# A change to a kernel

A Trainium2 kernel in Tile. Each change is traced through the code before it is run; then its result is given, and at the end why.

## The inputs

From the reference program:

~~~python
D_MODEL = 1024
BATCH = 1
SEQ = 512
DEPTH = 1
DEC_BATCH = 8
DEC_SEQ = 1
PAST_LEN = 1024
PAGE_SIZE = 128
MIX_WIDTH = D_MODEL
NSA_HEADS = 8
NSA_HEAD_DIM = 64
NSA_KV_GROUPS = 2
NSA_REP = NSA_HEADS // NSA_KV_GROUPS
NSA_WIDTH = NSA_HEADS * NSA_HEAD_DIM
CMP_BLOCK = 32
CMP_STRIDE = 16
CMP_RATIO = CMP_BLOCK // CMP_STRIDE
SLC_BLOCK = 64
SLC_TOPN = 16
WINDOW = 512
Q_BLOCK = 64
HGRN_HEADS = 4
HGRN_DK = 128
HGRN_DV = 128
HGRN_WIDTH = HGRN_HEADS * HGRN_DV
HGRN_CHUNK = 16
N_GROUPS = 4
EXPERTS_PER_GROUP = 4
N_EXPERTS = N_GROUPS * EXPERTS_PER_GROUP
EXPERT_TOPK = 2
D_EXPERT = 256
NORM_EPS = 1e-6
KV_COLS = NSA_KV_GROUPS * 2 * NSA_HEAD_DIM
NSA_GATE_COLS = 3 * NSA_HEADS
HGRN_QK_COLS = HGRN_HEADS * HGRN_DK
HGRN_V_COLS = HGRN_HEADS * HGRN_DV
IN_COLS = NSA_WIDTH + 3 * KV_COLS + NSA_GATE_COLS + 2 * HGRN_QK_COLS + 2 * HGRN_V_COLS
kernel_name = 'hymba_nsa_hgrn2_hmoe_step'
~~~

The reference program's inputs, by name, type and shape:

~~~text
x_prompt: float32 [1, 512, 1024]
x_sample: float32 [8, 1, 1024]
c_prompt: float32 [1, 1024]
c_sample: float32 [8, 1024]
cache_cmp_kv: float32 [1, 80, 128, 2, 2, 64]
cache_slc_kv: float32 [1, 80, 128, 2, 2, 64]
cache_win_kv: float32 [1, 8, 512, 2, 2, 64]
state_hgrn: float32 [1, 8, 4, 128, 128]
page_table: int32 [8, 8]
w_ada: float32 [1, 1024, 6144]
b_ada: float32 [1, 6144]
g_pre_mix: float32 [1, 1024]
g_post_mix: float32 [1, 1024]
g_pre_ffn: float32 [1, 1024]
g_post_ffn: float32 [1, 1024]
w_in: float32 [1, 1024, 3352]
w_phi1: float32 [1, 2, 32, 64, 64]
b_phi1: float32 [1, 2, 64]
w_phi2: float32 [1, 2, 64, 64]
g_nsa_out: float32 [1, 512]
hgrn_lb_logits: float32 [2, 512]
g_hgrn_out: float32 [1, 4, 128]
w_out: float32 [1, 1024, 1024]
w_route_group: float32 [1, 1024, 4]
b_route_group: float32 [1, 4]
w_route_expert: float32 [1, 1024, 16]
b_route_expert: float32 [1, 16]
w_exp_gate: float32 [1, 16, 1024, 256]
w_exp_up: float32 [1, 16, 1024, 256]
w_exp_down: float32 [1, 16, 256, 1024]
~~~

## The kernel

This version passes the check below. Parts that the changes do not touch are left out, as marked.

~~~python
import itertools
import math
import contextlib
from contextlib import ExitStack
import numpy as np
import concourse.bass as bass
import concourse.tile as tile
from concourse import mybir
from concourse.masks import make_identity
F32 = mybir.dt.float32
F32R = mybir.dt.float32r
BF = mybir.dt.bfloat16
# ... lines 13 to 17 left out
PSUM = bass.MemoryType.PSUM
DRAM = bass.MemoryType.DRAM
D = 1024
T = 520
NP = 512
# ... lines 23 to 29 left out
REUSE = "tile"
# ... lines 31 to 55 left out
ENG = "aadaaaaaddddddddddddddppppppddppppppaaaaddddadaappppaaaadpddppppppppaaaadaaadddddddddpppaaapadddddpddpppd"
ORD_W = "ffhhrlhhhlrfrgggaaaaalfagfllllglalaala"
ORD_M = "GLAESSTBKSSSSGLAEFLSSTBBBBKSSSSGLAEFLSSTBKSSSSGLAEFLSSTBKSSSSGLAEFLSSTBKSSGLAEFLSSTBKSSGLAEFLSSTBKGLAEFLSSTBKSSGLAEFLSSTKSSSSGLAEFLSSTKSSSSGLAEFLSSTKSSSSGLAEFLSSTKSSSSGLAEFLSSTKSSSSGLAEFLSSTKSSSSGLAEFLSSTKSSSSGLAEFLSSTKSSSSGLAEFLSSTKGLAEFLTK"
def body(tc, I, O):
    nc = tc.nc
    es = ExitStack()
    dve, act, pool, pe, sp = nc.vector, nc.scalar, nc.gpsimd, nc.tensor, nc.sync
    def stage():
        return es.enter_context(ExitStack())
    def open_pool(name, bufs, stack, side="left"):
        return stack.enter_context(tc.tile_pool(name=name, bufs=bufs, side=side, reuse_waits=REUSE))
    psum = []
    def banks(**bufs):
# ... lines 69 to 71 left out
        psum.append((st, st.enter_context(tc.tile_pool(name=f"ps{len(bufs)}", bufs=1, space=PSUM, reuse_waits=REUSE)), bufs))
# ... lines 73 to 80 left out
    def ps_t():
        return bank("pt", 512)
    def ps_o():
        return bank("po", 512)
    def ps_f():
# ... lines 86 to 89 left out
    def split(src, hi, lo, eng=None):
        act.activation(hi, src, AF.Copy)
        (eng or dve).tensor_tensor(lo, src, hi.bitcast(F32), op=ALU.subtract)
    def en(i):
        return {"d": dve, "p": pool}[ENG[i]]
    def copied(i, dst, src):
        if ENG[i] == "a":
            act.activation(dst, src, AF.Copy)
        else:
            en(i).tensor_copy(dst, src)
    def rsq(pl, ss, scale, out=None):
# ... lines 101 to 105 left out
        dve.tensor_scalar(x, ss, scale, EPS, op0=ALU.mult, op1=ALU.add)
# ... lines 107 to 118 left out
    def rstd(ss):
        act.activation(ss, ss, AF.Sqrt, scale=1.0 / D, bias=epst[0:ss.shape[0]])
# ... lines 121 to 136 left out
    def steps(g, n):
        for _ in range(n):
            if next(g, self_end) is self_end:
                return
            yield
    cst = open_pool("cst", 1, es)
    sm = open_pool("sm", 2, es)
    dr = es.enter_context(tc.tile_pool(name="dr", bufs=1, space=DRAM))
    H2 = dr.tile([T, D], F32, name="H2")
    Y = dr.tile([T, D], F32, name="Y")
    X1 = dr.tile([5, 128, D], F32, name="X1")
    MOD = dr.tile([2, 128, 512], F32, name="MOD")
    cT = cst.tile([128, KT, 32], F32, name="cT")
    sp.dma_start(cT, I["cT"])
    ident = cst.tile([128, 128], F32, name="ident")
    make_identity(nc, ident)
    ones = cst.tile([128, 128], F32, name="ones")
    pool.memset(ones, 1.0)
    triu = cst.tile([128, 128], F32, name="triu")
# ... lines 156 to 164 left out
    def paged(t, j0, n, src):
        with tc.manual_schedule(engines={sp.engine}):
            _, rs = nc.values_load_multi_w_load_instructions(
                ptab[0:1, j0:j0 + n], engines=[sp.engine], min_val=0, max_val=79,
                skip_runtime_bounds_check_because="page table entries are page numbers")
            for p in range(n):
                sp.dma_start(t[:, p], I[src][bass.ds(rs[p], 1)].rearrange("o p f -> p (o f)"))
# ... lines 172 to 185 stand in the diff
        lo, hi = slice(0, 64), slice(64, 128)
        if gq == 0:
            dve.scalar_tensor_tensor(mod[hi], mod[hi], 1.0, bg[hi, 1], op0=ALU.add, op1=ALU.mult)
        elif gq == 1:
            dve.tensor_tensor(mod[lo], mod[lo], bg[lo, 1], op=ALU.mult)
        else:
            dve.scalar_tensor_tensor(mod[lo], mod[lo], 1.0, bg[lo, 1], op0=ALU.add, op1=ALU.mult)
            dve.tensor_tensor(mod[hi], mod[hi], bg[hi, 1], op=ALU.mult)
        if gq:
            sp.dma_start(MOD[gq - 1], mod)
    s_nsa = stage()
    nsa_ = open_pool("nsa_", 1, s_nsa, "right")
    mixT = [None] * 4 + [nsa_.tile([128, T], F32, name=f"mixT{f}") for f in range(4, 8)]
    msn = nsa_.tile([128, 8, 32], F32, name="msn")
# ... lines 200 to 206 stand in the diff
    mslot = [lambda dt, *shp, c=c: mx_.tile([128, *shp], dt, name=f"mh{c}") for c in range(4)]
    s_nb = stage()
    nso = open_pool("nso", 1, s_nb, "right")
    kvn = nso.tile([128, 2, 8], F32, name="kvn")
    qn = nso.tile([128, 4, 8], F32, name="qn")
    VN = nso.tile([8, 2, 128], F32, name="VN")
    gfn = nso.tile([24, 8], F32, name="gfn")
    at1 = open_pool("at1", 1, s_nb, "right")
# ... lines 215 to 217 left out
    def gelu2(x, u):
# ... lines 219 to 221 left out
        act.activation(u, u, AF.Tanh, scale=C1)
# ... lines 223 to 226 left out
    sp.dma_start(w1c, I["wphi"])
    w2c = pc_.tile([64, 2, 64], F32, name="w2c")
    sp.dma_start(w2c, I["wphi2"])
    b1c = pc_.tile([64, 2], F32, name="b1c")
    sp.dma_start(b1c, I["b1"])
    cw = open_pool("cw", 1, s_cw)
    cq = open_pool("cq", 2, s_cw)
    def sample_compress():
        cgs = []
        def load():
            cg = cq.tile([128, 8, 2, 8, 16], F32, name="cg", bufs=NCG)
            paged(cg.rearrange("p b k s c -> p b (k s c)"), 8 * len(cgs), 8, "cc")
            cgs.append(cg)
        for b in range(8):
# ... lines 241 to 243 left out
            p = (ps_f if b % 2 and b < FIRST else ps_o)()
# ... lines 245 to 252 left out
            for k in range(2):
                act.activation(Bs[:, k, :, 0:64].rearrange("p g (b n) -> p g b n", n=8), vw[64:128, k], AF.Copy)
# ... lines 255 to 259 left out
            p2 = ps_t()
# ... lines 261 to 265 left out
            act.activation(KCS[:, b, :], p2[:, 0:64], AF.Copy, scale=0.5)
            act.activation(VCS[pb2:pb2 + 64, b // 2, :], p2[pb2:pb2 + 64, 64:192], AF.Copy, scale=0.5)
# ... lines 268 to 270 left out
    hhi = hp.tile([128, KT, T], F32R, name="hhi")
    hlo = hp.tile([128, KT, T], F32R, name="hlo")
    mod0 = p0.tile([128, 512], F32, name="mod0")
    ssx = p0.tile([128, 5], F32, name="ssx")
    xnT = p0.tile([128, KT, T], F32, name="xnT")
    modT = p0.tile([128, 4, 4, 32], F32, name="modT")
    wr0 = pc_.tile([128, KT, 128], F32, name="wr0")
    junk = p0.tile([128, D], BF, name="junk")
    act.dma_start(ptab, I["pt"])
# ... lines 280 to 285 stand in the diff
        act.dma_start(xin, I["xp"][t] if t < 4 else I["xs"])
        act.activation(junk[:n], xin, AF.Square, accum_out=ssx[:n, t:t + 1])
        r = rsq(p0, ssx[:n, t:t + 1], 1.0 / D)
        dve.tensor_scalar(xin, xin, r, None, op0=ALU.mult)
        for kk in range(2):
            pt = ps_t()
            for k in range(4):
                pe.transpose(pt[:, 128 * k:128 * k + n], xin[:, (4 * kk + k) * 128:(4 * kk + k + 1) * 128], ident[:n, :n])
            src = pt.rearrange("p (k t) -> p k t", k=4)[:, :, 0:n]
            dst = xnT[:, 4 * kk:4 * kk + 4, t * 128:t * 128 + n]
            if kk:
                act.activation(dst, src, AF.Copy)
# ... lines 298 to 303 left out
    was = itertools.cycle([lambda c=c: mslot[c](F32, D) for c in range(4)] + [lambda: p0.tile([128, D], F32, name="wa", bufs=1)] * NWA)
    samples = sample_compress()
    play(ORD_A, x=all_normed(), a=ada(0, lambda: next(was)(), lambda: ps_mm()[:, 0], mod0), s=steps(samples, ORD_A.count("s")))
# ... lines 307 to 309 left out
    pt = ps_t()
    for c in range(4):
        pe.transpose(pt[:, 128 * c:128 * c + 128], mod0[:, 128 * c:128 * c + 128], ident)
    act.activation(modT, pt.rearrange("p (c q r) -> p c q r", c=4, q=4), AF.Copy)
    x = xnT[:, :, NP:T]
# ... lines 315 to 318 left out
    split(x, hhi[:, :, NP:T], hlo[:, :, NP:T])
    for k in range(KT):
        sh, g1 = (modT[:, k % 4, q + k // 4, 8:9] for q in (0, 2))
        x = xnT[:, k, 0:NP]
        act.activation(hhi[:, k, 0:NP], x, AF.Identity, scale=g1, bias=sh)
        (pool if k in POOLK else dve).tensor_scalar(x, x, g1, sh, op0=ALU.mult, op1=ALU.add)
        dve.tensor_tensor(hlo[:, k, 0:NP], x, hhi[:, k, 0:NP].bitcast(F32), op=ALU.subtract)
    s0.close()
    wip = open_pool("wip", 2, s_h, "right")
    def proj(ft, q=sp):
# ... lines 329 to 343 left out
    KA, KC, KS, QS = [], [], [], []
# ... lines 345 to 347 left out
    for g in range(2):
        KA.append(nso.tile([128, 2, 32 + 2 * NP], F32R, name=f"ka{g}"))
        KC.append(KA[g][:, :, 0:32])
        KS.append(KA[g][:, :, 32:].rearrange("p q (k b n) -> p q b k n", k=4, b=2))
    SL = [2.0 ** -(h + 1) for h in range(8)]
    GT = nso.tile([128, 4, 3, 8], F32, name="GT")
    def nsa_kv(ft):
        br, kind = ft // 2, ft % 2
        o = wip.tile([128, T], F32, name="kvt")
        act.activation(v2(o), proj(ft, act), AF.Copy)
        sp.dma_start(O["kvT"][ft], o)
        if br == 0:
            for par in range(2):
                for g in range(2):
                    src = o[64 * g:64 * g + 64, 0:NP].rearrange("p (n s r) -> p r s n", s=8, r=2)[:, par]
                    pool.tensor_copy(cp[64 * par:64 * par + 64, kind, :, g, :], src)
        elif kind == 0:
            pool.tensor_copy(kvn[:, br - 1], o[:, NP:T])
            for g in range(2):
                a, b = slice(64 * g, 64 * g + 64), slice(64 - 64 * g, 128 - 64 * g)
                src, ks = o[a, 0:NP].rearrange("p (k n) -> p k n", k=4), KS[g]
                act.activation(ks[a, 0, br - 1], src, AF.Copy)
                act.activation(ks[b, 0, br - 1], src, AF.Copy)
                dve.tensor_tensor(ks[a, 1, br - 1], src, ks[a, 0, br - 1].bitcast(F32), op=ALU.subtract)
                dve.tensor_tensor(ks[b, 1, br - 1], src, ks[a, 0, br - 1].bitcast(F32), op=ALU.subtract)
        else:
            pt = ps_t()
            for t in range(4):
                pe.transpose(pt[:, 128 * t:128 * t + 128], o[:, 128 * t:128 * t + 128], ident)
            dve.tensor_copy(VT[:, :, br - 1, :], pt.rearrange("p (t c) -> p t c", t=4))
            pt = ps_t()
            pe.transpose(pt[0:8, 0:128], o[:, NP:T], ident)
            dve.tensor_copy(VN[:, br - 1, :], pt[0:8, 0:128])
    def nsa_q(ft):
        o = wip.tile([128, T], F32, name="kvt")
        act.activation(v2(o), proj(6 + ft, act), AF.Copy, scale=-0.125)
        pool.tensor_copy(qn[:, ft], o[:, NP:T])
        for par in range(2):
            h = 2 * ft + par
            a, b = slice(64 * par, 64 * par + 64), slice(64 - 64 * par, 128 - 64 * par)
            if h % 4 == 0:
                QS.append(nso.tile([128, 4, NP], F32R, name=f"qs{h // 4}"))
            qs = QS[h // 4][:, h % 4]
            act.activation(qs[a], o[a, 0:NP], AF.Copy, scale=1.0 / SL[h])
            dve.scalar_tensor_tensor(qs[b], o[a, 0:NP], 1.0 / SL[h], qs[a].bitcast(F32), op0=ALU.mult, op1=ALU.subtract)
    def nsa_gates():
# ... lines 394 to 404 left out
        gf = wip.tile([24, T], F32, name="kvt")
        act.activation(v2(gf), p[0:24, :, 0:260], AF.Sigmoid)
        pool.tensor_copy(gfn, gf[:, NP:T])
        pt = ps_t()
        for t in range(4):
            pe.transpose(pt[:, 32 * t:32 * t + 24], gf[:, 128 * t:128 * t + 128], ident[0:24, 0:24])
        dve.tensor_copy(GT, pt[:, 0:128].rearrange("p (t c) -> p t c", t=4)[:, :, 0:24].rearrange("p t (h b) -> p t b h", b=3))
    def prompt_compress():
# ... lines 413 to 421 left out
        act.activation(Bs, p4[64:128], AF.Copy)
# ... lines 423 to 430 left out
        act.activation(kcf, p2[0:64, 0:64], AF.Copy, scale=0.5)
        for g in range(2):
            src = kcf[:, 32 * g:32 * g + 32]
            for a in (slice(0, 64), slice(64, 128)):
                act.activation(KC[g][a, 0, :], src, AF.Copy)
# ... lines 436 to 440 left out
        for hh in range(4):
            a = slice(32 * hh, 32 * hh + 32)
# ... lines 443 to 452 left out
        prompt_compress()
        yield
        for ft in range(4):
            nsa_q(ft)
            yield
    s_w1 = stage()
# ... lines 459 to 465 stand in the diff
    banks(pp=2, mm=1, pt=3, po=1)
    s_hg = stage()
    hgo = open_pool("hgo", 1, s_hg)
    hq = hgo.tile([128, 4, T], F32, name="hq")
    hl = hgo.tile([128, 4, T], F32, name="hl")
    hv = hgo.tile([128, 4, 512], F32, name="hv")
# ... lines 472 to 482 left out
    def proj_steps(ft, out):
# ... lines 484 to 490 left out
        for hf in range(2):
            c = slice(260 * hf, 260 * hf + 260)
# ... lines 493 to 500 left out
    def ahead(gens):
# ... lines 502 to 504 left out
        for g, after_ in zip(gens, gens[1:] + [None]):
            if after_ is not None:
                next(after_)
            yield from g
    def hgrn_raw():
        outs = [(14 + h, hl[:, h]) for h in range(4)] + [(10 + h, hq[:, h]) for h in range(4)] + [(18 + h, mixT[4 + h]) for h in range(4)]
        yield from ahead(proj_steps(*o) for o in outs)
    s_rw = stage()
    rw = open_pool("rw", 1, s_rw)
    tb0 = rw.tile([128, NP], F32, name="tb0")
    tc0 = rw.tile([128, 4, 32], F32, name="tc0")
    slt = rw.tile([128, 8], F32, name="slt")
    BIG = 3e34
    pool.iota(tb0, pattern=[[-1, NP]], base=384, channel_multiplier=1, allow_small_or_imprecise_dtypes=True)
    pool.affine_select(out=tb0, in_=tb0, compare_op=ALU.is_ge, fill=BIG, base=384, pattern=[[-1, NP]], channel_multiplier=1)
    pool.iota(tc0, pattern=[[128, 4], [-16, 32]], base=-31, channel_multiplier=1, allow_small_or_imprecise_dtypes=True)
    pool.affine_select(out=tc0, in_=tc0, compare_op=ALU.is_ge, fill=BIG, base=-31, pattern=[[128, 4], [-16, 32]], channel_multiplier=1)
    pool.memset(tc0[:, :, 31:32], BIG)
    for h in range(8):
        pool.memset(slt[:, h:h + 1], SL[h])
# ... lines 525 to 538 stand in the diff
        if ev[0] % 2:
            act.activation(dst, src, AF.Copy)
        else:
            dve.tensor_copy(dst, src)
# ... lines 543 to 549 stand in the diff
        qc = slice(128 * i, 128 * i + 128)
        for h in range(8):
            g = h // 4
            sv = ps_mm().rearrange("p b n -> p (b n)")
            if i == 3:
                sc = ps_t()[:, 0:32]
                outs = [sc, sv[:, 0:512], sv[:, 512:1024]]
# ... lines 557 to 567 left out
            P = rw.tile([128, 2, 4, 128], F32, name="P", bufs=2)
            jn = rw.tile([128, NP], BF, name="jn")
            for br in range(2):
                p = P[:, br, 0:i + 1]
                dve.tensor_tensor_reduce(out=p, in0=sb[:, br], in1=tb0[:, 384 - 128 * i:512].rearrange("p (k n) -> p k n", n=128),
                                         scale=SL[h], scalar=1e31, op0=ALU.add, op1=ALU.min, accum_out=M[:, 0, i, br, h:h + 1])
                if i + h + br == 0:
                    tc.keep_in_program_order(act.preload_act_table_set("natural_log_exp_and_others"))
                act.activation(jn[:, 0:128 * (i + 1)], p.rearrange("p k n -> p (k n)"), AF.Exp, scale=-1.0,
                               bias=M[:, 0, i, br, h:h + 1], accum_out=M[:, 1, i, br, h:h + 1])
            yield
        mc = rw.tile([128, 4, 8], F32, name="mc", bufs=2)
# ... lines 580 to 587 left out
        en(56 + i).tensor_tensor(x, x, mc[:, 0].unsqueeze(2).to_broadcast([128, 8, 32]), op=ALU.subtract)
        en(60 + i).tensor_tensor(x, x, slt.unsqueeze(2).to_broadcast([128, 8, 32]), op=ALU.mult)
        dve.tensor_tensor(m, m, r, op=ALU.add)
        dve.tensor_tensor(m, m, nsl.unsqueeze(1).to_broadcast([128, 2, 8]), op=ALU.mult)
        c3 = rw.tile([128, 3, 2, 8], F32, name="c3", bufs=2)
        cb_ = rw.tile([128, 2, 8], BF, name="cb_", bufs=2)
        for q in range(2):
            dve.tensor_copy(cb_, m)
            dve.tensor_copy(c3[:, q], cb_)
            dve.tensor_tensor(m, m, c3[:, q], op=ALU.subtract)
        dve.tensor_copy(c3[:, 2], m)
        act.activation(x, x, AF.Exp, scale=-1.0)
        tails.append((i, x, mc, c3))
        yield
# ... lines 602 to 610 stand in the diff
        dve.tensor_tensor(mc[:, 3], mc[:, 2], GT[:, i, 0], op=ALU.mult)
        en(64 + i).tensor_tensor(x, x, mc[:, 3].unsqueeze(2).to_broadcast([128, 8, 32]), op=ALU.mult)
        yield
        pt = ps_t()
        for g in range(2):
            pe.transpose(pt[:, 128 * g:128 * g + 128], x[:, 4 * g:4 * g + 4, :], ident)
        copied(68 + i, pcT[:, i], pt[:, 0:256].rearrange("p (g q) -> p g q", g=2))
        yield
    def all_rows():
        for i in range(4):
            yield from rows(i)
    def all_tails():
        for i in range(4):
            yield from tail(*tails[i])
# ... lines 625 to 632 left out
    sp.dma_start(ts, I["ts"])
    tw = sa.tile([128, 512], F16, name="tw")
    sp.dma_start(tw, I["tw"])
    tcs = sa.tile([128, 64], F32, name="tcs")
    sp.dma_start(tcs, I["tcs"])
    gm = sa.tile([128, 128], F32, name="gm")
    sp.dma_start(gm, I["gm"])
    jj = sa.tile([128, 2, 14], F32, name="jj")
    sp.dma_start(jj, I["jj"])
    s24 = sa.tile([24, 35], F32, name="s24")
    sp.dma_start(s24, I["s24"])
    def sample_attention():
        rg = sa.tile([24, 8, 3], F32, name="rg")
        dve.tensor_tensor(rg, gfn.unsqueeze(2).to_broadcast([24, 8, 3]), s24[:, 32:35].unsqueeze(1).to_broadcast([24, 8, 3]), op=ALU.mult)
        p = ps_t()
        for bb in range(4):
            pe.matmul(p[32 * bb:32 * bb + 32, 0:6], s24[:, 0:32],
                      rg.rearrange("p (r b) c -> p b r c", b=4)[:, bb], start=True, stop=True)
# ... lines 651 to 654 left out
        for h in range(8):
            a, d = slice(64 * (h % 2), 64 * (h % 2) + 64), slice(64 * (h // 4), 64 * (h // 4) + 64)
            act.activation(qb[d, :, h], qn[a, h // 2], AF.Copy, scale=-1.0)
        for b in range(8):
            sp.dma_start(VCS[64 * (b % 2) + 63:64 * (b % 2) + 64, b // 2, :], VN[b:b + 1, 0, :])
# ... lines 660 to 664 left out
        for r in range(2):
            p = ps_t()
            for bb in range(4):
                b = 4 * r + bb
                o = p[32 * bb:32 * bb + 32]
# ... lines 670 to 679 left out
        dve.tensor_tensor(pcs, pcs, mx[:, 1].unsqueeze(2).to_broadcast([128, 2, 64]), op=ALU.mult)
        p = ps_t()
# ... lines 682 to 688 left out
        dve.tensor_tensor(pen, s14, mx[:, 2].unsqueeze(2).to_broadcast([128, 2, 14]), op=ALU.is_equal)
        dve.tensor_tensor(pen, pen, jj, op=ALU.mult)
        dve.tensor_reduce(mx[:, 3], pen, axis=AX.X, op=ALU.max)
        dve.tensor_tensor(pen, jj, mx[:, 3].unsqueeze(2).to_broadcast([128, 2, 14]), op=ALU.is_equal)
        dve.tensor_scalar(pen, pen, -1e30, None, op0=ALU.mult)
        dve.tensor_tensor(pcd[:, :, 0], pcs, gs[:, :, 0:1].to_broadcast([128, 2, 64]), op=ALU.mult)
        for r in range(2):
            yield
            SLK, WNK, SLV, WNV = [], [], [], []
            for bb in range(4):
                b = 4 * r + bb
                t_ = mslot[bb](F32, 8, 128)
                paged(t_, 8 * b, 8, "csk")
                SLK.append(t_)
            for bb in range(4):
                b = 4 * r + bb
                w_ = sa.tile([128, 512], F32, name="wnp", bufs=4)
                sp.dma_start(w_, I["cw"][b, :, 0])
                act.activation(w_[:, 0:1], kvn[:, 1, b:b + 1], AF.Copy)
                WNK.append(w_)
            for bb in range(4):
                b = 4 * r + bb
# ... lines 711 to 716 left out
                sp.dma_start(vnr, VN[b:b + 1, 1, :])
                pool.tensor_copy(w_[0:1, 0:128], vnr)
                WNV.append(w_)
            yield
            P = sa.tile([128, 1025], F32, name="Ps", bufs=1)
            for q in range(2):
                S = ps_t()
                for bb in range(4):
                    pe.matmul(S[32 * bb:32 * bb + 32, :], qb[:, 4 * r + bb, :], SLK[bb][:, 4 * q:4 * q + 4, :], start=True, stop=True)
                dve.tensor_tensor(P[:, 512 * q:512 * q + 512], S, ts[:, 512 * q:512 * q + 512], op=ALU.add)
            W = ps_t()
            for bb in range(4):
                pe.matmul(W[32 * bb:32 * bb + 32], qb[:, 4 * r + bb, :], WNK[bb], start=True, stop=True)
            yield
            blk = P[:, 64:960].rearrange("p (j c) -> p j c", c=64)
            pool.tensor_tensor(blk, blk, pen[:, r].unsqueeze(2).to_broadcast([128, 14, 64]), op=ALU.add)
            pool.tensor_copy(P[:, 1024:1025], sn[:, r])
            m4 = sa.tile([128, 6], F32, name="m4", bufs=2)
            dve.tensor_reduce(m4[:, 0:1], P, axis=AX.X, op=ALU.max)
            Pw = sa.tile([128, 512], F32, name="Pw", bufs=1)
            dve.tensor_tensor_reduce(out=Pw, in0=W, in1=tw, scale=1.0, scalar=-1e30, op0=ALU.add, op1=ALU.max, accum_out=m4[:, 1:2])
            dve.tensor_scalar(m4[:, 0:2], m4[:, 0:2], -1.0, None, op0=ALU.mult)
            act.activation(P, P, AF.Exp, bias=m4[:, 0:1], accum_out=m4[:, 2:3])
# ... lines 740 to 743 left out
            pool.tensor_scalar(P, P, m4[:, 4:5], None, op0=ALU.mult)
            pool.tensor_scalar(Pw, Pw, m4[:, 5:6], None, op0=ALU.mult)
            pool.tensor_copy(pcd[:, r, 0, 63:64], P[:, 1024:1025])
            pool.tensor_copy(pcd[:, r, 1], pcd[:, r, 0])
            blocks = [P[:, 128 * j:128 * j + 128] for j in range(8)] + [Pw[:, 128 * j:128 * j + 128] for j in range(4)]
            blocks.append(pcd[:, r].rearrange("p a b -> p (a b)"))
            po = ps_o()
            for b0 in range(0, 13, 4):
                m = min(4, 13 - b0)
                yield
                pt = ps_t()
                for q in range(m):
                    pe.transpose(pt[:, 128 * q:128 * q + 128], blocks[b0 + q], ident)
                PTs = sa.tile([128, 4, 128], F32, name="PTs", bufs=2)
                act.activation(PTs[:, 0:m], pt[:, 0:128 * m].rearrange("p (b q) -> p b q", b=m), AF.Copy)
                yield
                for q in range(m):
                    j = b0 + q
                    for bb in range(4):
                        b = 4 * r + bb
                        bs = slice(32 * bb, 32 * bb + 32)
                        o = po[bs, 0:128]
                        if j < 8:
                            pe.matmul(o, PTs[:, q, bs], SLV[bb][:, j, :], start=(j == 0), stop=False)
                        elif j < 12:
                            pe.matmul(o, PTs[:, q, bs], WNV[bb][:, 128 * (j - 8):128 * (j - 8) + 128], start=False, stop=False)
                        else:
                            a = slice(64 * (b % 2), 64 * (b % 2) + 64)
# ... lines 772 to 774 left out
            act.activation(os_, po[:, 0:128], AF.Copy)
            pt = ps_t()
            pe.transpose(pt[:, 0:128], os_, ident)
            pv4 = pt[:, 0:128].rearrange("p (b w) -> p w b", b=4)
            for h in range(8):
                a, d = slice(64 * (h % 2), 64 * (h % 2) + 64), slice(64 * (h // 4), 64 * (h // 4) + 64)
# ... lines 781 to 784 left out
        ps = ps_t()
# ... lines 786 to 791 left out
    play(ORD_C, P=hgrn_raw(), r=all_rows(), t=all_tails(), s=sample_attention(), w=copy_windows())
# ... lines 793 to 796 left out
    hk = hmx.tile([128, 4, T], F32, name="hk")
    OC = hq[:, :, 0:NP].rearrange("p h (c v) -> p h c v", c=4)
# ... lines 799 to 805 left out
    def gated_raw():
        act.activation(hk, hl, AF.Sigmoid, scale=-1.0)
        act.activation(hl, hl, AF.Sigmoid)
        for h in range(4):
            pool.tensor_scalar(hk[:, h], hk[:, h], lbt[:, 5, h:h + 1], None, op0=ALU.mult)
            dve.tensor_scalar(hsn[:, 0, h], hl[:, h, NP:T], lbt[:, 5, h:h + 1], lbt[:, 4, h:h + 1], op0=ALU.mult, op1=ALU.add)
        yield
        act.activation(hq, hq, AF.Silu)
        for h in range(4):
            act.activation(mixT[4 + h], mixT[4 + h], AF.Silu)
# ... lines 816 to 822 stand in the diff
        yield
    def hgrn_values():
        kvs = [wip.tile([128, T], F32, name="kvt") for h in range(2)]
        def turned_values(h):
            o = kvs[h % 2]
            yield from proj_steps(22 + h, o)
            pt = ps_t()
# ... lines 830 to 838 stand in the diff
        return x.unsqueeze(3).to_broadcast([128, 4, n, 32])
    def mix(h):
        pt = ps_t()
        for c in range(4):
            pe.transpose(pt[:, 128 * c:128 * c + 128], hl[:, h, 128 * c:128 * c + 128], ident)
        lt = hmx.tile([128, 4, 128], F32, name="lt")
        copied(h, lt, pt.rearrange("p (c d) -> p c d", c=4))
        yield
        pb = ps_t()
# ... lines 848 to 850 left out
        copied(4 + h, B, pb.rearrange("p (c j t) -> p c j t", c=4, j=4))
# ... lines 852 to 854 left out
        en(8 + h).tensor_tensor(dl, B, bm.unsqueeze(3).to_broadcast([128, 4, 4, 32]), op=ALU.subtract)
        sx = sxs[h % 2]
        en(12 + h).tensor_tensor(sx[:, 0], be.unsqueeze(2).to_broadcast([128, 4, 4]), bm, op=ALU.subtract)
        copied(12 + h, sx[:, 1], bm)
        for j in range(3):
            en(12 + h).tensor_tensor(sx[:, 2 + j, :, 0:3 - j], bm[:, :, j + 1:4], bm[:, :, j:j + 1].to_broadcast([128, 4, 3 - j]), op=ALU.subtract)
        copied(12 + h, sx[:, 5, 0, :], be)
        e1 = hmx.tile([128, 4, 4, 32], F32, name="e1")
        act.activation(e1, dl, AF.Exp)
        act.activation(dl, dl, AF.Exp, scale=-1.0)
# ... lines 865 to 868 left out
        q4 = hq[:, h, 0:NP].rearrange("p (c j t) -> p c j t", c=4, j=4)
        k4 = hk[:, h, 0:NP].rearrange("p (c j t) -> p c j t", c=4, j=4)
        en(16 + h).tensor_tensor(diag, q4, e1, op=ALU.mult)
        KM = hmx.tile([128, 4, 4, 32], F32, name="KM")
        en(20 + h).tensor_tensor(KM, k4, dl, op=ALU.mult)
        ks_ = hmx.tile([128, 4, 4, 32], F32, name="kst")
        en(24 + h).tensor_tensor(ks_, KM, bc(sx[:, 0]), op=ALU.mult)
        for j in range(3):
            en(28 + h).tensor_tensor(qj[:, j, :, j + 1:4, :], diag[:, :, j + 1:4, :], bc(sx[:, 2 + j, :, 0:3 - j], 3 - j), op=ALU.mult)
        QE = hmx.tile([128, 4, 4, 32], F32, name="QE")
        en(32 + h).tensor_tensor(QE, diag, bc(sx[:, 1]), op=ALU.mult)
        yield
        pt = ps_t()
        for c in range(4):
            pe.transpose(pt[:, 128 * c:128 * c + 128], ks_[:, c], ident)
        KT_ = hmx.tile([128, 4, 128], F32, name="KTt")
        copied(36 + h, KT_, pt.rearrange("p (c d) -> p c d", c=4))
        pa = ps_t()
# ... lines 887 to 890 left out
        dve.tensor_tensor(AT, pa.rearrange("p (c t) -> p c t", c=4), triu.unsqueeze(1).to_broadcast([128, 4, 128]), op=ALU.mult)
        yield
        pk = ps_f()
        for c in range(4):
            pe.matmul(pk[:, 128 * c:128 * c + 128], KT_[:, c], hv[:, c, 128 * h:128 * h + 128], start=True, stop=True)
        S = hmx.tile([128, 4, 128], F32, name="S")
        copied(40 + h, S[:, 0], pk[:, 0:128])
        for c in range(1, 4):
            dve.scalar_tensor_tensor(S[:, c], S[:, c - 1], EB[:, c:c + 1], pk[:, 128 * c:128 * c + 128], op0=ALU.mult, op1=ALU.add)
        sp.dma_start(O["ph"][:, h], S[:, 3])
        yield
        po = ps_f()
        for c in range(4):
            o = po[:, 128 * c:128 * c + 128]
            pe.matmul(o, AT[:, c], hv[:, c, 128 * h:128 * h + 128], start=True, stop=(c == 0))
            if c:
                pe.matmul(o, QE[:, c], S[:, c - 1], start=False, stop=True)
        copied(44 + h, OC[:, h], po.rearrange("p (c v) -> p c v", c=4))
        sqj = hmx.tile([128, 4, 128], F32, name="dl")
        en(48 + h).tensor_tensor(sqj, OC[:, h], OC[:, h], op=ALU.mult)
        dve.tensor_reduce(ssq[:, h], sqj, axis=AX.X, op=ALU.add)
        rh = rsq(hmx, ssq[:, h], 1.0 / 128)
        if ENG[52 + h] == "a":
            for c in range(4):
                act.activation(OC[:, h, c], OC[:, h, c], AF.Copy, scale=rh[:, c:c + 1])
        else:
            en(52 + h).tensor_tensor(OC[:, h], OC[:, h], rh.unsqueeze(2).to_broadcast([128, 4, 128]), op=ALU.mult)
        yield
        pt = ps_t()
        for c in range(4):
            pe.transpose(pt[:, 128 * c:128 * c + 128], OC[:, h, c, :], ident)
        dve.scalar_tensor_tensor(mixT[4 + h][:, 0:NP], pt, gh[:, h:h + 1], mixT[4 + h][:, 0:NP], op0=ALU.mult, op1=ALU.mult)
        yield
    mx4 = [mix(h) for h in range(4)]
    gens = dict(v=hgrn_values(), g=gated_raw(), **{"4567"[h]: mx4[h] for h in range(4)})
    for c in ORD_D:
        next(gens[c], None)
    drained({c: gens[c] for c in "vg"})
    s_h.close()
# ... lines 930 to 935 stand in the diff
    def attn(i):
        qc = slice(128 * i, 128 * i + 128)
        a = slice(32 * i, 32 * i + 6)
        ob = ps_o()
        last = []
        for h in range(8):
            o = ob[64 * (h % 2):64 * (h % 2) + 64, 128 * (h // 2):128 * (h // 2) + 128]
            pe.matmul(o, Vb[:, h // 4, h % 4, :], pcT[:, i, h // 4, :], start=(h < 2), stop=False)
        for g in range(2):
            def scores(n, j):
                S = ps_mm()
                for br in range(2):
                    pe.matmul(S[:, br], AK[a, i - j], AG[a, 8 * br + 4 * g:8 * br + 4 * g + 4], start=True, stop=False)
                    for q in range(2):
                        pe.matmul(S[:, br], KS[g][:, q, br, j], QS[g][:, :, qc], start=False, stop=(q == 1))
                PT = at.tile([128, 2, 4, 128], F32, name="PT", bufs=3)
                S4 = S.rearrange("p b (h q) -> p b h q", h=4)
                for h in range(4):
                    act.activation(PT[:, :, h], S4[:, :, h], AF.Exp, scale=-SL[4 * g + h])
# ... lines 955 to 962 left out
            for n, j in enumerate([i, *range(i)]):
# ... lines 964 to 966 left out
                last.append(s_)
# ... lines 968 to 970 left out
        sqt = at.tile([128, 4, 128], F32, name="sqt")
        act.activation(sqt, ob.rearrange("p (f q) -> p f q", f=4), AF.Square)
        ps = ps_t()
        for f in range(4):
            pe.matmul(ps[:, 0:1], sqt[:, f], ones[:, 0:1], start=(f == 0), stop=(f == 3))
        copied(80 + i, ssn[:, i:i + 1], ps[:, 0:1])
        for f in range(4):
            src = ob[:, 128 * f:128 * f + 128]
            if ENG[76 + i] == "a":
                act.activation(mhi[f][:, qc], src, AF.Copy, scale=gn[:, f:f + 1])
# ... lines 981 to 984 left out
    def hgrn_samples():
        hg = hgn
        S0 = [None] * 4
        def load(r):
            S0[r] = hg.tile([128, 2, 4, 128], F32, name="S0", bufs=2)
            act.dma_start(S0[r], I["s0"][:, 2 * r:2 * r + 2])
        def decay(r):
            f = hsn[:, 0, :, 2 * r:2 * r + 2].rearrange("p h b -> p b h").unsqueeze(3).to_broadcast([128, 2, 4, 128])
            en(84 + r).tensor_tensor(S0[r], S0[r], f, op=ALU.mult)
        load(0)
        load(1)
        qm = hg.tile([128, 4, 8, 32], F32, name="qm")
        pool.memset(qm, 0.0)
        diag = bass.AP(tensor=qm.tensor, offset=qm.offset, ap=[list(qm.ap[0]), [256, 4], [33, 8]])
        pool.tensor_copy(diag, hsn[:, 2])
        yield
# ... lines 1001 to 1010 stand in the diff
                b = 2 * r + bb
# ... lines 1012 to 1026 stand in the diff
            po = ps_t()
            for bb in range(2):
                for h in range(4):
                    pe.matmul(po[32 * h:32 * h + 32, 0:128], qm[:, h, 2 * r + bb], S0[r][:, bb, h], start=(bb == 0), stop=(bb == 1))
            if r == 0:
                act.activation(osn, po[:, 0:128], AF.Copy)
            else:
                dve.tensor_tensor(osn, osn, po[:, 0:128], op=ALU.add)
# ... lines 1035 to 1037 left out
        ss1 = hg.tile([128, 1], F32, name="ss1")
        sq = hg.tile([128, 128], F32, name="sq")
        act.activation(sq, osn, AF.Square, accum_out=ss1)
        r1 = rsq(hg, ss1, 1.0 / 128)
        dve.tensor_scalar(osn, osn, r1, None, op0=ALU.mult)
        yield
        pt = ps_t()
        pe.transpose(pt[:, 0:128], osn, ident)
        for h in range(4):
            dve.scalar_tensor_tensor(msn[:, 4 + h, 0:8], pt[:, 32 * h:32 * h + 8], gh[:, h:h + 1], hsn[:, 3, h], op0=ALU.mult, op1=ALU.mult)
    hs = hgrn_samples()
    gens.update(h=hs, **{"abcd"[i]: attn(i) for i in range(4)})
    with contextlib.ExitStack() as order:
# ... lines 1051 to 1058 left out
        slot = [lambda dt, c=c: wpa.tile([128, D], dt, name=f"ewr{c}") for c in range(6)]
        hslot = [lambda dt, c=c: wpa.tile([128, D], dt, name=f"ewh{c}") for c in range(4)]
        high = [h(F32R) for h in hslot]
        mh2 = [wpa.tile([128, D], F32R, name=f"mhh{c}") for c in range(4)]
# ... lines 1063 to 1065 left out
        def load_wout(s_):
            c = len(raw)
            raw.append(slot[s_](F32))
            sp.dma_start(raw[c], I["wo"][c // 4, KKS[c % 4]])
# ... lines 1070 to 1073 left out
        def wout_half(hf, wh, wl):
            for q, kk in enumerate(KKS):
                c = 4 * hf + q
                lo = slot[(4, 5, 0, 1, 8, 9, 2, 3)[c]](F32R)
                split(raw[c], high[c], lo, en(93 + c))
# ... lines 1079 to 1081 left out
        def first_half():
# ... lines 1083 to 1087 left out
            for h in range(4):
                split(mixT[4 + h][:, 0:NP], mhh[h], mlh[h], en(101 + h))
# ... lines 1090 to 1095 left out
    xslot = [lambda dt, t=t: res.tile([128, D], dt, name=f"x1{t}") for t in range(5)]
    x1 = [x(F32)[:128 if t < 4 else 8] for t, x in enumerate(xslot)]
    gslot = lambda dt: res.tile([128, D], dt, name="GF")
# ... lines 1099 to 1114 left out
    for t in range(5):
        n = 128 if t < 4 else 8
        act.dma_start(Y[128 * t:128 * t + n].rearrange("t (a b) -> t a b", a=4), zero[0:n].unsqueeze(1).to_broadcast([n, 4, 256]))
    high += [res.tile([128, D], F32R, name=f"ewi{c}") for c in range(4)]
    slot += [lambda dt, c=c: res.tile([128, D], dt, name=f"ewr{c}") for c in range(6, 10)]
# ... lines 1120 to 1123 left out
    def load_next():
        k = len(loaded)
        loaded.append(ring[k](F32))
        sp.dma_start(loaded[k], I["ew"][k // 6, k % 6])
# ... lines 1128 to 1180 left out
        row = pl.tile([8, 2, 512], F32, name="row", **kw)
# ... lines 1182 to 1221 left out
        dve.tensor_tensor(wrb, wrt, bT.unsqueeze(2).to_broadcast([128, KT, 32]), op=ALU.mult)
# ... lines 1223 to 1268 left out
    raws, parts, at, used = {}, {}, {}, set()
# ... lines 1270 to 1479 left out
        pt = ps_t()
# ... lines 1481 to 1520 left out
        dve.tensor_tensor(k3, kb.unsqueeze(1).to_broadcast([128, 16, 16]), kb.unsqueeze(2).to_broadcast([128, 16, 16]), op=ALU.is_gt)
        dve.tensor_tensor(k3, k3, late.unsqueeze(1).to_broadcast([128, 16, 16]), op=ALU.mult)
# ... lines 1523 to 1534 left out
        dve.tensor_tensor(oh8, pin.unsqueeze(1).to_broadcast([128, NOV, 16]), j8.unsqueeze(2).to_broadcast([128, NOV, 16]), op=ALU.is_le)
# ... lines 1536 to 1664 left out
def layout(i):
# ... lines 1666 to 1674 left out
    bg = np.zeros((3, 4, 32, 2, 512), np.float32)
# ... lines 1676 to 1693 left out
    dm = np.zeros((128, 8), np.float32)
# ... lines 1695 to 1698 left out
    ak, ag = np.zeros((128, 4, 128), np.float32), np.zeros((128, 128), np.float32)
# ... lines 1700 to 1789 left out
~~~

## The check

Each version is built for the chip and then run in the instruction-level simulator with its race detector on. The run must end, and the outputs must be finite and agree with the reference within bounds. A version can fail by a data race, a semaphore race, a deadlock, NaN or inf, wrong values, a read of memory that it has not written, or a refusal by the build. The simulator fills memory that was never written with NaN and refuses most reads of bytes that still belong to an earlier tile. Tile gives a tile its slot at its first write; tiles of one tag take their slots in the order in which the code first writes them, while other ready work may be reordered; a deadlock over slots is found when the kernel is built.

## Change 1, to the kernel above

~~~diff
--- before.py
+++ after.py
@@ -172,14 +172,20 @@
     def ada(gq, tiles, ps_1, mod):
         p = ps_1()
         for k in range(KT):
+            if gq:
+                w2 = tiles()
+                sp.dma_start(w2, I["wa"][gq, k].rearrange("j p n -> p j n"))
             for j in range(2):
-                wa = tiles()
-                sp.dma_start(wa, I["wa"][gq, k, j])
+                if gq:
+                    wa = w2[:, j]
+                else:
+                    wa = tiles()
+                    sp.dma_start(wa, I["wa"][gq, k, j])
                 for q in range(2):
                     r = slice(64 * j + 32 * q, 64 * j + 32 * q + 32)
                     pe.matmul(p[r, :], sT[:, k, :], wa[:, 512 * q:512 * q + 512], start=(k == 0), stop=(k == KT - 1))
             yield
-        bg = tiles().rearrange("p (a b) -> p a b", a=2)
+        bg = (tiles()[:, 0] if gq else tiles()).rearrange("p (a b) -> p a b", a=2)
         sp.dma_start(bg, I["bg"][gq])
         mod = bg[:, 0] if mod is None else mod
         dve.tensor_tensor(mod, p, bg[:, 0], op=ALU.add)
@@ -200,7 +206,9 @@
     gn = nsa_.tile([128, 4], F32, name="gn")
     ssn = nsa_.tile([128, 4], F32, name="ssn")
     hsn = nsa_.tile([128, 4, 4, 8], F32, name="hsn")
-    hvs = nsa_.tile([8, 512], F32, name="hvs")
+    hvs = nsa_.tile([128, 4, 32], F32, name="hvs")
+    dm = nsa_.tile([128, 8], F32, name="dm")
+    hkp = nsa_.tile([128, 4, 32], F32, name="hkp")
     KCS = nsa_.tile([128, 8, 64], F32, name="KCS")
     VCS = nsa_.tile([128, 4, 128], F32, name="VCS")
     mx_ = open_pool("mx", 1, s_nsa, "right")
@@ -280,6 +288,9 @@
     act.dma_start(sel, I["sel"])
     act.dma_start(gn, I["gn"])
     pool.memset(msn, 0.0)
+    act.dma_start(dm, I["dm"])
+    pool.memset(hvs, 0.0)
+    pool.memset(hkp, 0.0)
     def normed(t):
         n = 128 if t < 4 else 8
         xin = p0.tile([128, D], F32, name="xin", bufs=3)[:n]
@@ -459,7 +470,7 @@
     wap = open_pool("wa1", 1, s_w1)
     def modulations():
         for gq in (1, 2):
-            yield from ada(gq, lambda: wap.tile([128, D], F32, name="wa", bufs=2), ps_f, None)
+            yield from ada(gq, lambda: wap.tile([128, 2, D], F32, name="wa", bufs=2), ps_f, None)
     play(ORD_B, n=nsa_projections(), s=samples, a=modulations())
     s_w1.close()
     s_cw.close()
@@ -525,14 +536,6 @@
     nsl = rw.tile([128, 8], F32, name="nsl")
     for h in range(8):
         pool.memset(nsl[:, h:h + 1], -1.0 / SL[h])
-    akf = rw.tile([128, 2, 4, 128], F32, name="P", bufs=2)[:, 0]
-    act.dma_start(akf, I["ak"])
-    AK = at1.tile([128, 4, 128], BF, name="AK")
-    dve.tensor_copy(AK, akf)
-    AG = at1.tile([128, 16, 128], BF, name="AG")
-    agf = rw.tile([128, 2, 4, 128], F32, name="P", bufs=2)[:, 0, 0]
-    act.dma_start(agf, I["ag"])
-    dve.tensor_copy(AG, agf.unsqueeze(1).to_broadcast([128, 16, 128]))
     ev = [0]
     def evac(dst, src):
         ev[0] += 1
@@ -543,7 +546,7 @@
     M = rw.tile([128, 2, 4, 2, 8], F32, name="M")
     pc = at1.tile([128, 4, 8, 32], F32, name="pc")
     pcT = pc.rearrange("p i (g x) n -> p i g (x n)", g=2)
-    tails = []
+    tails, cbs = [], []
     def rows(i):
         N = 256 * (i + 1)
         cuts = ((0, 288), (0, 272, 544), (0, 512, 800), (0, 32, 544, 1056))[i]
@@ -602,9 +605,9 @@
     def tail(i, x, mc, c3):
         pt = ps_t()
         pe.transpose(pt[0:48, 0:128], c3.rearrange("p a b h -> p (a b h)"), ident)
-        cb = rw.tile([48, 128], BF, name="cb", bufs=2)
+        cb = at1.tile([48, 128], F32R, name=f"cb{i}")
+        cbs.append(cb)
         copied(72 + i, cb, pt[0:48, 0:128])
-        act.dma_start(AG[32 * i + 3:32 * i + 6], cb)
         dve.tensor_reduce(mc[:, 1], x, axis=AX.X, op=ALU.add)
         dve.tensor_scalar(mc[:, 1], mc[:, 1], 1e-30, None, op0=ALU.max)
         dve.reciprocal(mc[:, 2], mc[:, 1])
@@ -816,7 +819,7 @@
         yield
         for h in range(4):
             act.activation(hl[:, h, 0:NP], hl[:, h, 0:NP], AF.Ln, scale=lbt[:, 5, h:h + 1], bias=lbt[:, 4, h:h + 1])
-        pool.tensor_copy(hsn[:, 1], hk[:, :, NP:T])
+        pool.tensor_copy(hkp[:, :, 0:8], hk[:, :, NP:T])
         pool.tensor_copy(hsn[:, 2], hq[:, :, NP:T])
         for h in range(4):
             pool.tensor_copy(hsn[:, 3, h], mixT[4 + h][:, NP:T])
@@ -830,9 +833,7 @@
             for t in range(4):
                 pe.transpose(pt[:, 128 * t:128 * t + 128], o[:, 128 * t:128 * t + 128], ident)
             dve.tensor_copy(hv[:, :, 128 * h:128 * h + 128], pt.rearrange("p (t c) -> p t c", t=4))
-            pt = ps_t()
-            pe.transpose(pt[0:8, 0:128], o[:, NP:T], ident)
-            dve.tensor_copy(hvs[:, 128 * h:128 * h + 128], pt[0:8, 0:128])
+            pool.tensor_copy(hvs[:, h, 0:8], o[:, NP:T])
             yield
         yield from ahead(turned_values(h) for h in range(4))
     def bc(x, n=4):
@@ -930,6 +931,16 @@
     banks(mm=2, pt=2, po=1, pf=1)
     s_at = stage()
     at = open_pool("at", 1, s_at, "right")
+    akf = at.tile([128, 4, 128], F32, name="sqt")
+    act.dma_start(akf, I["ak"])
+    agf = at.tile([128, 128], F32, name="agf")
+    act.dma_start(agf, I["ag"])
+    AK = at.tile([128, 4, 128], F32R, name="AK")
+    dve.tensor_copy(AK, akf)
+    AG = at.tile([128, 16, 128], F32R, name="AG")
+    dve.tensor_copy(AG, agf.unsqueeze(1).to_broadcast([128, 16, 128]))
+    for i in range(4):
+        act.dma_start(AG[32 * i + 3:32 * i + 6].bitcast(F32), cbs[i].bitcast(F32))
     hgn = open_pool("hgn", 1, s_at, "right")
     mhs = [m(F32R, 2, NP) for m in mslot]
     mhi, mlo = ([mhs[2 * q + f // 2][:, f % 2] for f in range(4)] for q in range(2))
@@ -1001,10 +1012,10 @@
         decay(0)
         decay(1)
         pt = ps_t()
-        for h in range(4):
-            pe.transpose(pt[0:8, 128 * h:128 * h + 128], hsn[:, 1, h], ident)
-        kTs = hg.tile([8, 512], F32, name="kTs")
-        copied(92, kTs, pt[0:8, :])
+        pe.transpose(pt[:, 0:128], hkp, ident)
+        pe.transpose(pt[:, 128:256], hvs, ident)
+        kvs_ = hg.tile([128, 2, 128], F32, name="kTs")
+        copied(92, kvs_, pt[:, 0:256].rearrange("p (a b) -> p a b", a=2))
         osn = hg.tile([128, 128], F32, name="osn")
         for r in range(4):
             for bb in range(2):
@@ -1012,15 +1023,15 @@
                 yield
                 if r > 1 and bb == 0:
                     decay(r)
-                vmb = hg.tile([8, 512], F32, name="vmb", bufs=2)
+                vmb = hg.tile([128, 128], F32, name="vmb", bufs=2)
                 if ENG[88 + r] == "a":
-                    act.activation(vmb, hvs, AF.Copy, scale=ident[0:8, b:b + 1])
+                    act.activation(vmb, kvs_[:, 1], AF.Copy, scale=dm[:, b:b + 1])
                 else:
-                    en(88 + r).tensor_scalar(vmb, hvs, ident[0:8, b:b + 1], None, op0=ALU.mult)
+                    en(88 + r).tensor_scalar(vmb, kvs_[:, 1], dm[:, b:b + 1], None, op0=ALU.mult)
                 pv_ = ps_t()
                 for h in range(4):
-                    c = slice(128 * h, 128 * h + 128)
-                    pe.matmul(pv_[:, c], kTs[:, c], vmb[:, c], start=True, stop=True)
+                    a = slice(32 * h, 32 * h + 8)
+                    pe.matmul(pv_[:, 128 * h:128 * h + 128], kvs_[a, 0], vmb[a], start=True, stop=True)
                 dve.tensor_tensor(S0[r][:, bb], S0[r][:, bb], pv_.rearrange("p (h v) -> p h v", h=4), op=ALU.add)
             act.dma_start(O["sh"][:, 2 * r:2 * r + 2], S0[r])
             yield
~~~

### Trace

1. The hunks, in order.
- `ada`: for `gq` 1 and 2, one DMA loads both `j` halves into `w2` [128, 2, D]; `bg` becomes half of such a tile.
- `nsa_`: `hvs` becomes [128, 4, 32]; new `dm` [128, 8] and `hkp` [128, 4, 32].
- Setup: `dm` loaded; `hvs` and `hkp` zeroed on GpSimd.
- `modulations`: tag `wa` in `wa1`, 2 slots, 4 KiB to 8 KiB each.
- The `akf`, `AK`, `AG`, `agf` block leaves the `rw` stage.
- New list `cbs`.
- `tail`: `cb` moves to `at1`, F32R, tags `cb0` to `cb3`; its DMA into `AG` leaves.
- `gated_raw`: sample keys go to `hkp[:, :, 0:8]`, not `hsn[:, 1]`.
- `turned_values`: transpose and copy replaced by a GpSimd copy into `hvs[:, h, 0:8]`.
- `at`: `akf` (tag `sqt`), `agf`, `AK`, `AG` as F32R, four DMAs from `cbs`.
- `hgrn_samples`: two transposes into one `pt` bank, copied to `kvs_` [128, 2, 128].
- `vmb` becomes [128, 128], scaled by `dm`; four matmuls on rows 32h to 32h+8 into `pv_`.

2. `ada` slots. With `gq` = 1, k = 0 takes slot 0, k = 1 slot 1, k = 7 slot 1, and `bg` is the ninth tile, slot 0. Can a slot wait close a cycle? `bg` waits on the k = 6 matmuls only. It stays live until `sp.dma_start(MOD[gq - 1], mod)`, whose inputs come from `gq` = 1 alone. For `gq` = 2, k = 0 needs the slot of the earlier k = 7 and k = 1 needs the slot of `bg`; both are released by earlier work. No cycle forms.

3. `ada` values. `w2[:, j]` after "j p n -> p j n" equals the old `I["wa"][gq, k, j]`, with 4 KiB contiguous runs and the rearrangement on the DRAM side. The matmuls keep rows 64j + 32q: quadrants 0, 32, 64, 96, each with `start=(k == 0)`. `tiles()[:, 0]` is [128, 1024], split to [128, 2, 512] and fully written by the DMA before `bg[:, 0]` is read. The `gq` = 0 path is unchanged.

4. Space. `wa1` grows by 8 KiB per partition. `nsa_` changes from 2048 B (`hvs`) to 512 + 32 + 512 B. `at1` loses 1024 + 4096 B and gains 4 × 512 B. `at` gains 512 + 2048 + 8192 B; `akf` reuses the 2048 B `sqt` slot. Net, the attention stage grows by about 6.5 KiB less the shrink in `hgn` (`kTs` 2048 to 1024 B, `vmb` 2 × 2048 to 2 × 512 B), so about 2.5 KiB. The other pools are partly left out, so no total can be formed.

5. The removed block. Its two tiles of tag `P` (2 slots) went ahead of the `P` tiles of `rows`; removing them only removes slot waits, and the `rows` tiles write `p` before reading it. The only printed readers of `AK` and `AG` are in `attn`, which follows the new definition.

6. `cb` and `AG`. `copied(72 + i, ...)` reads PSUM. Counting `ENG`, positions 68 to 71 are "aaad" and 72 to 75 are "aaad", so the engines are ScalarE and VectorE, both with PSUM access. `at1` belongs to `s_nb`, the stage that also holds `KS`, `QS` and `pcT`, which `attn` reads, so `cbs` is alive at the new DMAs. `all_tails` appends i = 0 to 3 in order. The DMA for i = 0 writes partitions 3 to 5, for i = 3 partitions 99 to 101, 3 × 16 × 128 = 6144 = 48 × 128 elements. Both sides are viewed as F32, so no cast is asked of the ScalarE queue. The broadcast copy writes all of `AG` first and the DMAs overlap the same tile, a write-after-write that Tile tracks. Whether the build accepts an F32R matmul operand written through an F32 view, the Trainium skill does not say; the question stays open.

7. Tag `sqt`, one slot. `akf` is first written, read once by `dve.tensor_copy(AK, akf)`, then released; the `sqt` tile of `attn(0)` takes the slot afterwards. That copy depends on nothing in `attn`.

8. `hkp`, `hvs`, `dm`. The memsets cover all 128 columns, and the copies fill columns 32h + b for b = 0 to 7. All operands are SBUF, legal on GpSimd. `hsn[:, 1]` is now unwritten; its one printed reader, the old transpose, is removed too. `kvs[h % 2]` is read by the new copy before `proj_steps` for h + 2 in code order only if `ahead` allows it; the copy sits at the place of the old transpose of `o[:, NP:T]`, before the same `yield`, so the reads see the same version. The contents of `dm` in `layout` are left out.

9. The transposes. Each reads all 128 partitions and writes 128 columns of `pt`, 0:128 and 128:256. `ENG[92]` is "a", so ScalarE evacuates. Afterwards `kvs_[32h + b, 0]` is the key and `kvs_[32h + b, 1]` the value of head h, sample b. `vmb` is fully written from `kvs_[:, 1]`, with inputs all starting at partition 0.

10. The new matmuls, for b = 0:
- h = 0: operands on partitions 0 to 7, row tile 0, output `pv_[:, 0:128]`.
- h = 1: partitions 32 to 39, row tile 32, output columns 128:256.
- h = 2: partitions 64 to 71, row tile 64, columns 256:384.
- h = 3: partitions 96 to 103, row tile 96, columns 384:512.
The start partitions are legal tile positions, and `start=True, stop=True` with no accumulation makes the cleared bits harmless. But `pv_ = ps_t()` is one tile of 512 fp32 columns, one 2 KiB bank, and `kvs_[a, 0]` has 128 columns, so each matmul writes all four quadrants of that bank. The old code kept all four on partitions 0 to 7, a single row tile.

11. Does anything hold these four apart? The Trainium skill, "TensorE: Matmul & The Clock Gate", states that matmuls start and end in program order but that those in distinct row groups run concurrently, a few nanoseconds apart. The Trainium skill, "PSUM — Partial Sum Buffer", states that different row tiles of one tiling mode may not write one bank and quadrant at once, that software must synchronise them, and that collisions occur from 4 columns up; here each writes 128. The four instructions are adjacent on TensorE, share the same producers (`kvs_`, `vmb`), write disjoint columns, and get queue order only from Tile. No printed line puts a wait between them. The conflict recurs for every b from 0 to 7.

12. The matmuls in `attn`. Only the dtype changes: all K = 6 matmuls of one `attn(i)` use row tile 32i, and `br` selects separate banks of `S`.

13. Weighing. A refusal over space or the F32R view would come first, but neither is shown by the printed lines. The contents of `dm` could only give wrong values at the end. The row-tile conflict of steps 10 and 11 is present on every schedule. The forecast is a PSUM bank conflict among the four matmuls into `pv_`, first at b = 0.

Verdict before the run: it fails with a data race (chance of passing: 17 in 100).

### Result

The version failed with a data race.

~~~text
PsumBankConflict: PSUM bank conflict (core 0): PE WRITE(pt_4666) and the earlier PE WRITE(pt_4666) both use PSUM bank 2, partitions 0-31, and nothing orders them: the earlier instruction is PE instruction #2104 and engine PE is only synchronized with PE instructions through #2101. PSUM collision: two Tensor Engine matmuls from different row tiles (stationary operands at SBUF partitions 0 and 32, tiling mode 32x128) write the same PSUM bank quadrant (partitions 0-127 and 0-127) without ordering. The PE array runs different row tiles of one tiling mode concurrently; on trn2 this is NRT error 1004 (PSUM_COLLISION) at 4 or more fp32 columns per matmul and silently wrong sums at 1-2 columns.
Prior Instruction I-4667 :  PE Matmult wait:S[DVE_49]>=570 out=[dt.float32@pt_4666_set:[[512, 128], [1, 128]]] in=[dt.float32@vmb_4664_set:[[128, 8], [1, 128]], dt.float32@kTs_4585_set:[[256, 8], [1, 128]]] start_tensor_calc=True stop_tensor_calc=True tile_size=(32, 128) tile_position=(0, 0) 
Current Instruction I-4668 :  PE Matmult out=[dt.float32@pt_4666_set+128:[[512, 128], [1, 128]]] in=[dt.float32@vmb_4664_set+4096:[[128, 8], [1, 128]], dt.float32@kTs_4585_set+8192:[[256, 8], [1, 128]]] start_tensor_calc=True stop_tensor_calc=True tile_size=(32, 128) tile_position=(32, 0) 
~~~

## Trying a fix

Step 11 of the trace found this fault. I-4667 (h = 0, `tile_position=(0, 0)`) and I-4668 (h = 1, `tile_position=(32, 0)`, output at +128) both write `pt_4666`, bank 2. A repair can order different row tiles within a bank; a separate PSUM tile per head does so.

~~~diff
--- before.py
+++ after.py
@@ -1029,9 +1029,9 @@
                 else:
                     en(88 + r).tensor_scalar(vmb, kvs_[:, 1], dm[:, b:b + 1], None, op0=ALU.mult)
-                pv_ = ps_t()
                 for h in range(4):
                     a = slice(32 * h, 32 * h + 8)
-                    pe.matmul(pv_[:, 128 * h:128 * h + 128], kvs_[a, 0], vmb[a], start=True, stop=True)
-                dve.tensor_tensor(S0[r][:, bb], S0[r][:, bb], pv_.rearrange("p (h v) -> p h v", h=4), op=ALU.add)
+                    pv_ = ps_t()
+                    pe.matmul(pv_[:, 0:128], kvs_[a, 0], vmb[a], start=True, stop=True)
+                    dve.tensor_tensor(S0[r][:, bb, h], S0[r][:, bb, h], pv_[:, 0:128], op=ALU.add)
             act.dma_start(O["sh"][:, 2 * r:2 * r + 2], S0[r])
             yield
~~~

Two live `pt` tiles never share a bank, and a slot is reused only after the VectorE add that read its matmul, so row tiles in one bank are ordered. SBUF space is unchanged. Each b now takes four `pt` tiles from two slots; each is drained before the next is requested in code, so a slot deadlock looks unlikely. The contents of `dm` and faults hidden behind the first error remain the main risk. Chance of passing: 81 in 100.

The patched version passed the check.

The run confirms that a separate `pt` tile per head removes the conflict; the patched version was not run on a chip. The patch cures the fault: two live `pt` tiles never share a bank, and a slot passes to another row tile only after the VectorE add that read it. It keeps the four small matmuls and gives up part of their overlap: with two slots, h = 2 waits for the add of h = 0. One add of 512 columns becomes four of 128. The lines that define `bank` are left out, so that each `ps_t()` call gives a new tile of tag `pt` is read from its uses and from `banks(mm=2, pt=2, po=1, pf=1)`.

## Why change 1 failed

The deciding rule stands in the Trainium skill, "PSUM — Partial Sum Buffer": different row tiles of one tiling mode may not write one bank quadrant unsynchronised, even in disjoint columns. The original loop was protected because `kTs[:, c]` and `vmb[:, c]` all started at partition 0, one row tile.

A chip would meet this fault too: that page gives error 1004 from 4 columns per matmul, and these write 128 (not run).

The trace in hindsight. Steps 10 and 11 decided it, by the real cause.

Step 6 is false in one count: "positions 68 to 71 are "aaad" and 72 to 75 are "aaad"". They are "aaaa" and "daaa". Its finding, ScalarE or VectorE for `cb`, still holds. Step 11 is loose in "collisions occur from 4 columns up": error 1004 starts there, but 1 or 2 columns give silently wrong sums; with 128 columns nothing changes.

The first result settles two doubts: the build refused neither the space nor the `AG` write through `bitcast(F32)`. The pass of the patched version, which still scales `vmb` by `dm`, settles a third: the contents of `dm` give values within bounds. The message names h = 0 and h = 1; b = 0 is likely but not named.

Steps 2, 6, 8 and 12 rested partly on left-out lines: `KT`, the close of `s_nb`, the first lines of `ahead`, and the bank layout of `ps_mm`.

To carry over. When a change moves small-K matmul operands to start partitions 0, 32, 64 and 96, check where the outputs land: matmuls from different row tiles of one tiling mode must not write the same PSUM bank quadrant without a wait or an explicit drain between them, and disjoint columns do not separate them.
